# A change to a kernel

A Trainium2 kernel in raw Bass. Each change is traced through the code before it is run; then its result is given, and at the end why.

## The inputs

From the reference program:

~~~python
D_MODEL = 1024
BATCH = 1
SEQ = 256
DEPTH = 4
DEC_BATCH = 8
DEC_SEQ = 1
PAST_LEN = 256
PAGE_SIZE = 128
N_MIXERS = 3
N_LAYERS_A = (DEPTH + 2) // 3
N_LAYERS_B = (DEPTH + 1) // 3
N_LAYERS_C = DEPTH // 3
EPS = 1e-6
A_CHUNK = 128
A_HALF = 3 * D_MODEL
A_GROUPS = 8
A_GROUP_DIM = A_HALF // A_GROUPS
GLA_HEADS = 4
GLA_DK = D_MODEL // 2 // GLA_HEADS
GLA_DV = D_MODEL // GLA_HEADS
GLA_GATE_RANK = 16
GLA_GATE_NORM = 16.0
GLA_CHUNK = 64
GLA_PROJ = 2 * GLA_HEADS * GLA_DK + 2 * GLA_HEADS * GLA_DV + GLA_GATE_RANK
MOBA_HEADS = 16
MOBA_DH = D_MODEL // MOBA_HEADS
MOBA_BLOCK = 256
MOBA_TOPK = 3
MOBA_QBLK = 8
REL_BUCKETS = 32
REL_MAX_DIST = 128
D_FF = -(-8 * D_MODEL // (3 * 256)) * 256
kernel_name = "interleaved_sgu_gla_moba_decoder_step"
~~~

The reference program's inputs, by name, type and shape:

~~~text
x_prompt: float32 [1, 256, 1024]
x_sample: float32 [8, 1, 1024]
cache_k: float32 [1, 20, 128, 16, 64]
cache_v: float32 [1, 20, 128, 16, 64]
page_table: int32 [8, 2]
state_gla: float32 [1, 8, 4, 128, 256]
norm_mix: float32 [4, 1024]
norm_ffn: float32 [4, 1024]
norm_final: float32 [1024]
w_in_a: float32 [2, 1024, 6144]
ln_a_g: float32 [2, 3072]
ln_a_b: float32 [2, 3072]
w_s_a: float32 [2, 8, 128, 128]
b_s_a: float32 [2, 8, 128]
w_out_a: float32 [2, 3072, 1024]
w_in_b: float32 [1, 1024, 3088]
w_gate_b: float32 [1, 16, 512]
b_gate_b: float32 [1, 512]
gn_b: float32 [1, 256]
w_out_b: float32 [1, 1024, 1024]
w_in_c: float32 [1, 1024, 3072]
w_out_c: float32 [1, 1024, 1024]
rel_bias: float32 [32, 16]
w_up: float32 [4, 1024, 5632]
w_down: float32 [4, 2816, 1024]
~~~

## The kernel

This version passes the check below. Parts that the changes do not touch are left out, as marked.

~~~python
from contextlib import ExitStack
import concourse.bass as bass
from concourse import mybir
import numpy as np
F32 = mybir.dt.float32
F32R = mybir.dt.float32r
I32 = mybir.dt.int32
ALU = mybir.AluOpType
ACT = mybir.ActivationFunctionType
AX = mybir.AxisListType
P = 128
D = 1024
DC = D // P
SEQ = 256
# ... lines 15 to 19 left out
HALF = 3 * D
# ... lines 21 to 28 left out
MH, DH = 16, 64
NPAGES = 2
# ... lines 31 to 40 left out
SLOTS = 2
# ... lines 42 to 73 left out
    def did(self, instruction, name):
        assert self.names[self.at] == name, (self.names[self.at], name)
        self.at += 1
        instruction.then_inc(self.sem, 1)
# ... lines 78 to 101 left out
def build(nc, A):
    ph = make_plan()
    with ExitStack() as ctx:
# ... lines 105 to 107 left out
        ps = [allps[:, b, :] for b in range(8)]
# ... lines 109 to 111 left out
        def sb(name, shape, dt=F32):
            size = int(np.prod(shape[1:])) * 4
# ... lines 114 to 116 left out
        def over(name, host, offset, shape, dt=F32):
            start_of[name] = start_of[host] + offset
            return nc.alloc_sbuf_tensor_at(name, shape, dt, offset=start_of[host] + offset)
# ... lines 120 to 133 left out
        ones = sb("ones", [P, SEQ])
        ident = sb("ident", [P, P])
        halves = sb("halves", [P, 2])
        own = sb("own", [P, NSAMP])
# ... lines 138 to 141 left out
        table = sb("table", [1, NSAMP * NPAGES], I32)
# ... lines 143 to 152 left out
        acth = sb("acth", [P, HC, TOK], F32R)
        actl = sb("actl", [P, HC, TOK], F32R)
        feat = sb("feat", [P, HC, TOK])
        vt = sb("vt", [P, NBLK, HALF])
        vts = sb("vts", [NSAMP, HALF])
        assert top[0] <= 229344, top[0]
        TAIL = DC * TOK * 4
        xin = over("xin", "vt", 0, [P, NBLK + 1, D])
        col_rows = over("col_rows", "vt", 4 * 3 * D, [COLS, P])
        ln_rows = over("ln_rows", "vt", 4 * 3 * D + 512, [4 * HC, P])
        yout = over("yout", "acth", 0, [P, NBLK + 1, D])
        xs = over("xs", "feat", TAIL, [P, DC, TOK])
        x_sq = over("x_sq", "feat", 0, [P, DC, TOK])
        ws_nat = over("ws_nat", "acth", 0, [P, GROUPS, P])
        row_sum = over("row_sum", "acth", 4096, [P, GROUPS, P])
        ws_bias = over("ws_bias", "acth", 8192, [P, GROUPS, P])
        ln_shift = over("ln_shift", "actl", HC * (TOK - P) * 4, [P, HC, P])
# ... lines 170 to 182 left out
        v_tok = over("v_tok", "vt", 0, [P, NBLK, GH * DV])
        kd_tok = over("kd_tok", "vt", 12288, [P, NBLK, GH * DK])
        att = over("att", "vt", 16384, [P, GH, NBLK, P])
        att01 = over("att01", "vt", 20480, [P, GH, P])
        rr = over("rr", "vt", 22528, [P, GH, SEQ])
        lk = over("lk", "vt", 26624, [P, GH, SEQ])
        fade = over("fade", "vt", 30720, [P, GH * SEQ])
        ks = over("ks", "vt", 35840, [P, GH, NSAMP])
        ea = over("ea", "vt", 35968, [P, GH, NSAMP])
        v_rows = over("v_rows", "vt", 36096, [DC * NSAMP, P])
        v_flat = over("v_flat", "vt", 36608, [P, NSAMP, DC])
        states_up = over("states_up", "vt", 0, [P, NSAMP // 2, GH, DV])
        s_fin = over("s_fin", "vt", 16384, [P, GH, DV])
        v_row = over("v_row", "vt", 24576, [P, 2, D])
        v_scratch = nc.dram_tensor("sample_values", [NSAMP, D], F32)
        level_mask = over("level_mask", "gs", 0, [P, len(LEVELS), P], I32)
        o_sq = over("o_sq", "tbuf", 0, [P, DC, TOK])
        qz = over("qz", "acth", 0, [P, GH, NSAMP, 32])
        no_q = over("no_q", "acth", 4096, [P, P])
        loga = over("loga", "acth", TAIL, [P, GH, TOK])
        zt = over("zt", "acth", TAIL + 4224, [P, GH, TOK])
        one_step = over("one_step", "acth", TAIL + 8448, [P, GH, SEQ])
        rank_hi = over("rank_hi", "acth", TAIL + 12544, [P, DC, RANK], F32R)
        rank_lo = over("rank_lo", "acth", TAIL + 13056, [P, DC, RANK], F32R)
        gl = over("gl", "acth", TAIL + 13568, [RANK, TOK])
        states = over("states", "actl", TAIL, [P, NSAMP // 2, GH, DV])
        hstd = over("hstd", "actl", 2048, [P, TOK])
        hinv = over("hinv", "actl", 3104, [P, TOK])
        o_tok = over("o_tok", "actl", 4224, [P, DV])
        qk = over("qk", "actl", 5312, [P, GH, NSAMP])
        v_qk = over("v_qk", "actl", 5440, [P, DC, NSAMP])
        o_raw = over("o_raw", "actl", 5696, [P, DC, NSAMP])
        strip = over("strip", "acth", TAIL, [P, MH, 2 * P])
        tail_pages = over("tail_pages", "actl", TAIL, [P, 4, D])
        feat_pages = over("feat_pages", "feat", 2 * TAIL, [P, 2, D])
        q_row = over("q_row", "acth", 0, [P, 2, D])
        sel = over("sel", "tbuf", 0, [QROWS, NSAMP, P], F32R)
# ... lines 220 to 225 stand in the diff
        of_past = over("of_past", "sqsum", 0, [BUCKETS, SEQ + 1])
        sc = over("sc", "sq", 0, [P, NPAGES, P])
        logit = over("logit", "tbuf", 0, [P, 2, 2, 3 * P])
        prob_t = over("prob_t", "xl", 0, [P, 2, 2, 3 * P])
        slog = over("slog", "xl", 6144, [P, SEQ + 1])
        ext = over("ext", "xh", 0, [P, D])
        xh_page = over("xh_page", "xh", 0, [P, D])
        new_qk = over("new_qk", "xh", 4096, [P, DC, NSAMP])
        new_z = over("new_z", "xh", 4352, [P, NSAMP, DC, 2])
        new_own = over("new_own", "xh", 4864, [P, NSAMP])
        new_p = over("new_p", "xh", 4896, [NSAMP, P])
        sp_tok = over("sp_tok", "xh", 5408, [P, NPAGES, NSAMP, 2 * MH])
        scratch = nc.dram_tensor("bias_by_distance", [MH, STRIP + 1], F32)
        raw_landed = [sem(f"raw_landed{s}") for s in range(SLOTS)]
# ... lines 240 to 303 left out
        new_z_made = sem("new_z_made")
# ... lines 305 to 342 left out
        def stream(sp, name):
# ... lines 344 to 354 left out
            if name[0] == "out" and name[1] % 3:
# ... lines 356 to 358 left out
                else:
                    body(0, 0, lambda sp, n: sp_keys(sp, 3 * DC // 2 + n))
                    sp_pages(sp, NPG + 4, NPG + PAGE_SLOTS + 4)
                    sp_pages(sp, NPG + PAGE_SLOTS + 4, 2 * NPG)
# ... lines 363 to 392 left out
        def split_next(eng, name, i, t, half, last=False):
# ... lines 394 to 444 left out
            p0, t0 = at["piece"], at["tile"]
# ... lines 446 to 687 left out
        def scalar_setup(act):
            act.dma_start(ident[:, :], A["c_ident"]).then_inc(const_landed, 16)
            act.dma_start(halves[:, :], A["c_halves"]).then_inc(const_landed, 16)
            act.dma_start(own[:, :], A["c_own"]).then_inc(const_landed, 16)
# ... lines 692 to 694 left out
        def pe_load(pe):
            pe.wait_ge(const_landed, 64)
            pe.wait_ge(cols_landed, 80)
            pe.transpose(TURN[0][:, 0:COLS], col_rows[:, :], ident[0:COLS, 0:COLS]).then_inc(cols_turned, 1)
            pe.wait_ge(in_landed, 32)
            for m in range(DC):
# ... lines 701 to 704 left out
                pe.transpose(bank[:, SEQ:TOK], xin[0:NSAMP, NBLK, m * P:(m + 1) * P],
                             ident[0:NSAMP, 0:NSAMP]).then_inc(tile_made, 1)
# ... lines 707 to 709 left out
        def vector_load(dve):
            dve.memset(eps[:, :], EPS).then_inc(ones_done, 1)
            dve.memset(ones[:, :], 1.0).then_inc(ones_done, 1)
# ... lines 713 to 750 left out
        VS_GROUPS = 5
# ... lines 752 to 758 left out
        def pool_sgu(pool, layer):
            s = sgu_number(layer)
            at = ph[("in", layer)]
            pool.wait_ge(tile_made, 1) if layer == 0 else pool.wait_ge(mm_done, 2 * at["piece"])
# ... lines 763 to 771 left out
            for n, (lo, hi) in enumerate(VS_ROWS):
                sgu_s.wait(pool, (f"row{n}", s))
                pool.dma_start(rows[lo:hi, :], vs_row[0:hi - lo, n, :]).then_inc(vs_stored, 16)
        VS_ROWS = ((0, 5 * HC), (5 * HC, NSAMP * HC))
        def pe_sgu(pe, layer, new_norm):
# ... lines 777 to 796 left out
            for i in range(2 * HC):
# ... lines 798 to 815 left out
                if i == 8:
                    pe.wait_ge(ws_masked, s + 1)
                    pe.wait_ge(rms_done, new_norm + 1)
                    for g in range(GROUPS):
                        pe.transpose(W_BANKS[g // 4][:, (g % 4) * P:(g % 4 + 1) * P], ws_nat[:, g, :],
                                     ident[:, :]).then_inc(ws_turned, 1)
# ... lines 822 to 846 left out
        def vector_sgu(dve, layer):
# ... lines 848 to 850 left out
            did, wv, ws, wt = sgu_v.did, sgu_v.wait, sgu_s.wait, sgu_t.wait
# ... lines 852 to 910 left out
            def gate(c):
# ... lines 912 to 914 left out
                dve.tensor_tensor(u, u, prompt_cols(vt, c), ALU.mult).then_inc(gated, 1)
                if c % 4 == 3 and c < 4 * VS_GROUPS or c >= 4 * VS_GROUPS:
                    lo = c - 3 if c < 4 * VS_GROUPS else c
# ... lines 918 to 985 left out
        def scalar_sgu(act, layer):
# ... lines 987 to 993 left out
            def high(c):
# ... lines 995 to 998 left out
                act.activation(acth[:, c, :], feat[:, c, :], ACT.Copy).then_inc(ah_done, 1)
# ... lines 1000 to 1072 left out
        def pe_final(pe):
            pe.wait_ge(bank_read, LAST + 6)
            for c in range(DC):
                if c == 6:
# ... lines 1077 to 1079 left out
                    for b in range(NBLK + 1):
                        n, side = (P, slice(b * P, b * P + P)) if b < NBLK else (NSAMP, slice(SEQ, TOK))
                        pe.matmul(ps[2][0:n, b:b + 1], sqsum[:, side], ones[:, 0:1], start=True, stop=False,
                                  skip_group_check=True)
# ... lines 1084 to 1090 left out
                pe.transpose(ps[c // 4][0:NSAMP, side], xs[:, c, SEQ:TOK], ident[:, :]).then_inc(tile_made, 1)
# ... lines 1092 to 1165 left out
        def pe_gla_in(pe, new_norm):
            p0, t0, w = IN1["piece"], IN1["tile"], gla_v.wait
            for i in range(3 * DC):
# ... lines 1169 to 1194 left out
                if i == DC:
                    w(pe, "r0")
                    gla_s.wait(pe, "lk")
                    for h in HEADS:
                        for b in range(NBLK):
                            at = (h % 2) * SEQ + b * P
                            mm = pe.matmul(DIAGONAL[h // 2][:, at:at + P], lk[:, h, b * P:(b + 1) * P],
                                           feat[:, h, b * P:(b + 1) * P], start=True, stop=True,
                                           skip_group_check=True)
# ... lines 1204 to 1222 left out
        def level_scores(pe, n):
# ... lines 1224 to 1230 left out
            else:
                for h in HEADS:
                    for b in range(NBLK):
                        at = (h * NBLK + b) * P // 2
                        for k0 in range(0, P, max(2 * m, STRIPE)):
# ... lines 1236 to 1238 left out
                            mm = pe.matmul(SCORES[k0:k0 + keys, at + k0 // 2:at + (k0 + width) // 2]
                                           .rearrange("p (n m) -> p n m", m=m),
                                           lk[:, h, b * P + k0:b * P + k0 + keys], right, start=True, stop=True,
                                           skip_group_check=True, tile_position=(0, k0))
            gla_t.did(mm, f"lv{n}")
        def sample_output(pe, b):
            if b == 0:
                gla_v.wait(pe, "qz")
                pe.matmul(SAMPLE_O[:, 0:DV], no_q[:, :], ones[:, 0:DV], start=True, stop=False,
                          skip_group_check=True)
# ... lines 1249 to 1274 left out
        def prompt_output(pe, h):
# ... lines 1276 to 1279 left out
            if h == 3:
                gla_v.wait(pe, "os")
# ... lines 1282 to 1318 left out
        def vector_gla_in(dve):
            did, wv, ws, wt = gla_v.did, gla_v.wait, gla_s.wait, gla_t.wait
# ... lines 1321 to 1389 left out
        def first_level(dve):
            did, wv, ws = gla_v.did, gla_v.wait, gla_s.wait
# ... lines 1392 to 1409 left out
        def level(dve, n):
            did, wv, wt = gla_v.did, gla_v.wait, gla_t.wait
# ... lines 1412 to 1441 left out
        def sample_sum(dve):
            did, wv, wt = gla_v.did, gla_v.wait, gla_t.wait
# ... lines 1444 to 1467 left out
        def mixed_lo(dve, c, k):
            dve.wait_ge(ah_done, G0["act"] + c + k)
            dve.tensor_tensor(actl[:, c:c + k, :], feat[:, DC + c:DC + c + k, :],
                              acth[:, c:c + k, :].bitcast(F32), ALU.subtract).then_inc(al_done, k)
        def mixed_hi(act, name, c, k):
            gla_v.wait(act, name)
            act.activation(acth[:, c:c + k, :], feat[:, DC + c:DC + c + k, :], ACT.Copy).then_inc(ah_done, k)
        def scalar_gla_in(act):
            did, wv, ws, wt = gla_s.did, gla_v.wait, gla_s.wait, gla_t.wait
            p0, t0 = IN1["piece"], IN1["tile"]
# ... lines 1478 to 1481 left out
            for i in range(3 * DC):
# ... lines 1483 to 1486 left out
                if i == 3:
                    wv(act, "z3")
# ... lines 1489 to 1494 left out
                if i == 6:
                    wv(act, "loga")
# ... lines 1497 to 1499 left out
                if i == DC - 1:
                    act.wait_ge(bank_read, t0 + DC)
                    did(act.activation(lk[:, :, :], feat[:, GH:2 * GH, 0:SEQ], ACT.Copy), "lk")
                    did(act.activation(ks[:, :, :], feat[:, GH:2 * GH, SEQ:TOK], ACT.Copy), "ks")
                if DC <= i < 2 * DC:
                    c = i - DC
                    wt(act, f"tv{c}")
                    did(act.activation(v_tok[:, :, c * P:(c + 1) * P], TURN[c % 2][:, 0:SEQ]
                                       .rearrange("p (b t) -> p b t", b=NBLK), ACT.Copy), f"tv{c}")
                if i == 2 * DC - 1:
                    act.wait_ge(bank_read, t0 + 2 * DC)
                    did(act.activation(v_flat[:, :, :], feat[:, DC:2 * DC, SEQ:TOK]
                                       .rearrange("p c b -> p b c"), ACT.Copy), "vf")
                    wt(act, "so7")
                    did(act.activation(o_tok[:, :], SAMPLE_O[:, 0:DV], ACT.Copy), "otok")
                if i == 2 * DC:
                    wt(act, "ot")
                    did(act.activation(v_rows[:, :], SAMPLE_O[0:DC * NSAMP, VROW_AT:VROW_AT + P], ACT.Copy),
# ... lines 1518 to 1520 left out
                if i == 2 * DC + 1:
                    output_done(act, GH - 1)
                    wv(act, "os")
                    ws(act, "gain")
                    for e in range(2):
                        mm = act.activation(feat[:, DC + e:2 * DC:2, SEQ:TOK], o_raw[:, e:DC:2, :], ACT.Copy,
# ... lines 1527 to 1529 left out
                if i == 2 * DC + 2:
                    wt(act, "hs")
# ... lines 1532 to 1547 left out
        def output_done(act, h):
            gla_t.wait(act, f"o{h}")
            gla_s.wait(act, "gain")
            for e in range(2):
                mm = act.activation(feat[:, DC + 2 * h + e, 0:SEQ], OUTPUTS[h][:, e * SEQ:(e + 1) * SEQ],
                                    ACT.Copy, scale=small[:, 14 + e:15 + e])
# ... lines 1554 to 1557 left out
        def scalar_state(act, m):
            if m == 2:
                for b in range(NBLK):
                    gla_t.wait(act, f"kt{b}")
                    gla_s.did(act.activation(kd_tok[:, b, :], TURN[b][:, :], ACT.Copy), f"kt{b}")
            if m == 4:
                for e in range(2):
                    gla_t.wait(act, f"st{e}")
                    gla_s.did(act.activation(s_fin[:, 2 * e:2 * e + 2, :], (ps[7], ps[5])[e][:, :]
                                             .rearrange("p (h v) -> p h v", h=2), ACT.Copy), f"sf{e}")
        def scalar_sample(act, i, h):
            b = i - 1
            if 0 <= b < NSAMP:
                act.wait_ge(state_landed[b % 4], 16 * (2 + b // 4 + 1))
                state = states_up[:, b % 4, h, :]
                gla_s.did(act.activation(state, state, ACT.Copy, scale=ea[:, h, b:b + 1]), f"sm{b}_{h}")
# ... lines 1574 to 1593 left out
        def sp_raw_states(sp, piece):
            if piece == 5:
                sp.wait_ge(mm_done, 2 * IN1["piece"])
            for b in RAW_STATES.get(piece, ()):
# ... lines 1598 to 1606 left out
        def sp_load_value(sp, b):
            sp.dma_start(v_row[:, b % 2, :], v_scratch.ap()[b:b + 1, :].broadcast_to([P, D]))\
# ... lines 1609 to 1621 left out
                sp_load_sample(sp, piece - 2)
            b, odd = (piece - 8) // 2, piece % 2
            if 0 <= b < NSAMP and not odd:
                sp_store_sample(sp, b)
            if 0 <= b < 4 and odd:
                sp.wait_ge(state_stored[b], 16)
                sp_load_sample(sp, b + 4)
            if piece == 2 * NSAMP + 8:
                for slot in range(4):
                    sp.wait_ge(state_stored[slot], 32)
        M0, IN2 = ph[("mix", 2)], ph[("in", 2)]
        NPG = NSAMP * NPAGES
        MP = MH // 2
        moba_v = Steps(sem("moba_vector"),
# ... lines 1636 to 1671 stand in the diff
            n -= NPG
            return n if n < PAGE_SLOTS + 4 else n % 4
        def page_of(n):
            if n < NPG:
                return n
            turn, group = (n - NPG) // 4, (n - NPG) % 4
            return NPAGES * (2 * group + turn // NPAGES) + turn % NPAGES
        def load_page(eng, n):
            page = page_of(n)
            cache = A["cache_k"] if n < NPG else A["cache_v"]
            number = eng.value_load(table[0:1, page:page + 1], min_val=0, max_val=NPOOL - 1)
            eng.dma_start(page_slot(n), cache[0][bass.ds(number, 1), :, :, :]
                          .rearrange("a p h d -> p (a h d)"))\
                .then_inc(keys_landed[n % PAGE_SLOTS] if n < NPG else values_landed[value_place(n)], 16)
# ... lines 1686 to 1688 left out
        def pool_moba(pool):
# ... lines 1690 to 1702 left out
            pool.dma_start(A["k_new_prompt"][0, 0].rearrange("(b p) h d -> p b (h d)", p=P),
                           vt[:, :, D:2 * D]).then_inc(k_stored, 16)
            store(pool, A["k_new_sample"][0].rearrange("b o h d -> (b o) (h d)"), vts[:, D:2 * D])
            pool.wait_ge(mm_done, 2 * ph[("out", 2)]["piece"])
            pool.memset(sp_tok[:, :, :, :], 0.0).then_inc(new_z_made, 1)
# ... lines 1708 to 1710 left out
            pool.tensor_tensor(new_z[:, :, :, :], new_qk[:, :, :].rearrange("p c b -> p b c").unsqueeze(3)
                               .broadcast_to([P, NSAMP, DC, 2]),
                               halves[:, :].unsqueeze(1).unsqueeze(1).broadcast_to([P, NSAMP, DC, 2]), ALU.mult)\
                .then_inc(new_z_made, 1)
            pool.wait_ge(unturned, 2 * (IN2["turn"] + 2 * DC))
            store(pool, A["v_new_prompt"][0, 0].rearrange("(b p) h d -> p b (h d)", p=P),
                  vt[:, :, 2 * D:3 * D])
            store(pool, A["v_new_sample"][0].rearrange("b o h d -> (b o) (h d)"), vts[:, 2 * D:3 * D])
# ... lines 1719 to 1729 left out
        def sp_pages(sp, first, last):
            for n in range(first, last):
                if n < NPG + PAGE_SLOTS:
                    sp.wait_ge(keys_multiplied, n - PAGE_SLOTS + 1)
                elif n == NPG + PAGE_SLOTS:
                    sp.wait_ge(mm_done, 2 * IN2["piece"] + 3 * DC)
                elif n == NPG + PAGE_SLOTS + 1:
                    sp.wait_ge(keys_summed, NPG)
                elif n < NPG + PAGE_SLOTS + 4:
# ... lines 1739 to 1745 left out
        LATE_SPLITS = {3 + n: (IN2["piece"] + 3 * DC // 2 + n // 2, n % 2) for n in range(2 * SLOTS)}
# ... lines 1747 to 1749 left out
        def pe_score(pe, k):
            for e in range(2):
                r = slice(DH * e, DH * e + DH)
                pe.matmul(SB[:, e, 0:SEQ], feat[r, k, P:SEQ], feat[r, DC + k, 0:SEQ],
                          start=True, stop=True, skip_group_check=True)
                mm = pe.matmul(SB[:, e, SEQ:SEQ + P], feat[r, k, 0:P], feat[r, DC + k, 0:P],
                               start=True, stop=True, skip_group_check=True)
            moba_t.did(mm, f"s{k}")
        def vector_logits(dve, k):
# ... lines 1759 to 1762 left out
            for n, (lo, hi) in enumerate(BLOCKS):
                for e in range(2):
                    moba_v.did(dve.tensor_tensor_reduce(
                        out=logit[:, i, e, lo:hi], in0=SB[:, e, lo:hi], in1=by_key(2 * k + e, hi - lo),
                        op0=ALU.add, op1=ALU.min, scale=-1.0, scalar=FAR,
                        accum_out=softs[:, i, 0, n, e:e + 1]), f"l{'ab'[n]}{k}_{e}")
        def scalar_exps(act, k):
            i = k % 2
            for n, (lo, hi) in enumerate(BLOCKS):
                for e in range(2):
                    moba_v.wait(act, f"l{'ab'[n]}{k}_{e}")
                    moba_s.did(act.activation(logit[:, i, e, lo:hi], logit[:, i, e, lo:hi], ACT.Exp,
# ... lines 1775 to 1777 left out
        def pe_heads(pe, new_norm):
            t0, p0, q0 = IN2["tile"], IN2["piece"], IN2["turn"]
            def turn(m):
# ... lines 1781 to 1787 left out
                for b in range(NBLK):
                    pe.transpose(out[:, b * P:(b + 1) * P], src[:, b * P:(b + 1) * P], ident[:, :])
                pe.transpose(out[0:NSAMP, SEQ:SEQ + P], src[:, SEQ:TOK], ident[:, :]).then_inc(turned, 1)
            for i in range(3 * DC):
# ... lines 1792 to 1805 left out
                if i == 5:
                    pe.wait_ge(rinv_done, IN2["norm"])
                    for b in range(NBLK + 1):
                        n = P if b < NBLK else NSAMP
                        mm = pe.matmul(TURN2[1][0:n, b:b + 1], rinv[:, b * P:b * P + n], ident[:, 0:1],
                                       start=True, stop=True, skip_group_check=True)
# ... lines 1812 to 1822 left out
                if i in SPREAD_AT:
# ... lines 1824 to 1827 left out
                    for e in range(2):
                        mm = pe.matmul(QB[:, e, :], sel[:, b, :], q_split[:, e * 512:(e + 1) * 512], start=True,
                                       stop=True, skip_group_check=True)
# ... lines 1831 to 1869 left out
        def key_scores(dve, n):
            b = n // NPAGES
            dve.wait_ge(keys_landed[n % PAGE_SLOTS], 16 * (n // PAGE_SLOTS + 1))
            dve.wait_ge(q_ready, b + 1)
            dve.tensor_tensor(prod[:, n % 2, :], page_slot(n), q_row[:, b % 2, :], ALU.mult)\
                .then_inc(keys_multiplied, 1)
            dve.wait_ge(keys_multiplied, n + 1)
            dve.tensor_reduce(sc[:, n % NPAGES, b * MH:(b + 1) * MH], prod[:, n % 2, :]
                              .rearrange("p (h d) -> p h d", h=MH), AX.X, ALU.add)\
                .then_inc(keys_summed, 1)
        def scalar_heads(act):
            p0, q0, t0 = IN2["piece"], IN2["turn"], IN2["tile"]
            def finish_turn(m):
                act.wait_ge(turned, q0 + m - DC + 1)
                bank, side = TURN2[m % 2], slice(m * P, (m + 1) * P)
                if m < 2 * DC:
                    act.activation(vt[:, :, side], bank[:, 0:SEQ].rearrange("p (b t) -> p b t", b=NBLK),
                                   ACT.Copy).then_inc(unturned, 1)
                    act.activation(vts[:, side], bank[0:NSAMP, SEQ:SEQ + P], ACT.Copy).then_inc(unturned, 1)
                    return
                for b in range(NBLK):
                    mm = act.activation(vt[:, b, side], bank[:, b * P:(b + 1) * P], ACT.Copy,
                                        scale=rinv_t[:, b:b + 1])
                mm.then_inc(unturned, 1)
                act.activation(vts[:, side], bank[0:NSAMP, SEQ:SEQ + P], ACT.Copy,
                               scale=rinv_t[0:NSAMP, NBLK:NBLK + 1]).then_inc(unturned, 1)
            scalar_rms(act, IN2["norm"] - 1)
            for i in range(3 * DC):
                p, half, slot = p0 + i // 2, i % 2, i // 2 % SLOTS
                if i == DC:
                    act.wait_ge(bank_read, t0 + DC)
                    act.activation(q_copies[:, :, :, :], feat[:, 0:DC, SEQ:TOK].unsqueeze(2)
                                   .broadcast_to([P, DC, QROWS // NSAMP, NSAMP]), ACT.Copy)\
# ... lines 1903 to 1907 left out
                if i == 6:
                    act.wait_ge(rinv_turned, 1)
                    act.activation(rinv_t[:, 0:NBLK], TURN2[1][:, 0:NBLK], ACT.Copy)
                    act.activation(rinv_t[0:NSAMP, NBLK:NBLK + 1], TURN2[1][0:NSAMP, NBLK:NBLK + 1], ACT.Copy)\
                        .then_inc(rinv_t_done, 1)
                    act.wait_ge(rinv_t_done, 1)
                if i == 4:
                    act.activation(sel[:, :, :], ident[0:QROWS, 0:NSAMP].unsqueeze(2)
                                   .broadcast_to([QROWS, NSAMP, P]), ACT.Copy).then_inc(sel_made, 1)
                    act.wait_ge(sel_made, 1)
                    act.activation(sel[LO_ROW:QROWS, :, :], ident[LO_ROW:QROWS, LO_ROW:QROWS].unsqueeze(2)
                                   .broadcast_to([NSAMP, NSAMP, P]), ACT.Copy).then_inc(sel_made, 1)
                if i == DC:
                    for e in range(2):
                        act.wait_ge(q_turned, 4 * e + 4)
                        act.activation(q_split[:, e * 4 * P:(e + 1) * 4 * P], QB[0:QROWS, e, :], ACT.Copy)\
                            .then_inc(q_copied, 1)
                if i >= 2 * DC:
# ... lines 1926 to 1928 left out
                    act.activation(gbuf[:, i % BANKS, :], ps[i % BANKS][:, 0:TOK], ACT.Copy)\
                        .then_inc(v_read, 1)
                if i in SPREAD_AT:
                    b = SPREAD_AT[i]
                    act.wait_ge(q_spread, b + 1)
                    need(act, keys_multiplied, NPAGES * (b - 1))
                    act.activation(q_row[:, b % 2, :], QB.rearrange("p e d -> p (e d)"), ACT.Copy)\
# ... lines 1936 to 1947 left out
        def pe_moba(pe):
            did, wv, ws = moba_t.did, moba_v.wait, moba_s.wait
            def sample_values(r):
                if r == 0:
                    pe.wait_ge(v_read, DC)
                    wv(pe, "np")
                    ws(pe, "spt1")
                    for e in range(2):
                        pe.matmul(ACC[:, e, :], new_p[:, :],
                                  vts[:, 2 * D + e * 512:2 * D + (e + 1) * 512], start=True,
                                  stop=False, skip_group_check=True)
                for e in range(2):
                    for g in range(4):
                        n = NPG + 4 * r + g
                        b, pg = page_of(n) // NPAGES, page_of(n) % NPAGES
                        if e == 0:
                            pe.wait_ge(values_landed[value_place(n)], 16 * (r // 3 + 1))
                        q = slice(32 * g, 32 * g + 32)
                        mm = pe.matmul(ACC[q, e, :], sp_tok[:, pg, b, :],
                                       page_slot(n)[:, e * 512:(e + 1) * 512],
                                       start=False, stop=(r == 3), skip_group_check=True,
                                       tile_position=(0, 32 * g))
                did(mm, f"pv{r}")
            for k in range(MP + 2):
                if 1 <= k < MP - 1:
                    wv(pe, f"lb{k}_1")
                    pe_score(pe, k + 1)
                if k == 0:
# ... lines 1976 to 1982 stand in the diff
                                       own[:, :], start=True, stop=True, skip_group_check=True)
                    did(mm, "os")
                if 1 <= k <= MP:
                    g = k - 1
                    wv(pe, f"nb{g}")
                    if g:
                        ws(pe, f"pt{g - 1}")
                    for e in range(2):
                        for t in range(3):
# ... lines 1992 to 2016 stand in the diff
                        pr = prob_t[:, g % 2, e, :]
                        pe.matmul(out[r, 0:P], v[0], pr[:, SEQ:SEQ + P], start=True,
                                  stop=True, skip_group_check=True)
                        pe.matmul(out[r, P:SEQ], v[0], pr[:, 0:P], start=True, stop=False,
                                  skip_group_check=True)
                        mm = pe.matmul(out[r, P:SEQ], v[1], pr[:, P:SEQ], start=False,
# ... lines 2023 to 2028 stand in the diff
                                          slog[:, pg * P:(pg + 1) * P], ident[:, :])
                    did(mm, "spt")
                    wv(pe, "own")
                    did(pe.transpose(MISC[0:NSAMP, 384:512], new_own[:, :], ident[:, :]), "pnt")
        def vector_moba(dve):
            did, wt, ws = moba_v.did, moba_t.wait, moba_s.wait
# ... lines 2035 to 2041 stand in the diff
                if 1 <= k <= MP:
                    g, i = k - 1, (k - 1) % 2
                    ws(dve, f"eb{g}_1")
                    did(dve.reciprocal(softs[:, i, 2, :, :], softs[:, i, 1, :, :]), f"ri{g}")
                    moba_v.wait(dve, f"ri{g}")
                    for n, (lo, hi) in enumerate(BLOCKS):
# ... lines 2048 to 2056 stand in the diff
                    did(dve.tensor_scalar(slog[:, :], slog[:, :], small[:, 2:3], None, ALU.mult),
                        "spn")
# ... lines 2059 to 2076 stand in the diff
                                          head_of[:, :].unsqueeze(2).broadcast_to([P, MH, DH]), ALU.mult),
                        "ext")
            dve.wait_ge(ah_done, M0["act"] + DC)
            dve.tensor_tensor(actl[:, 0:DC, SEQ:TOK], OS[:, 0:DC * NSAMP]
# ... lines 2081 to 2102 stand in the diff
                if 1 <= k <= MP:
                    g = k - 1
                    wt(act, f"t{g}")
                    if g >= 2:
                        wt(act, f"o{g - 2}")
                    did(act.activation(prob_t[:, g % 2, :, :], TB[:, :, 0:3 * P], ACT.Copy), f"pt{g}")
# ... lines 2109 to 2115 stand in the diff
                            sp_tok[:, :, e::2, MH * e:MH * e + MH],
                            MISC[:, 0:SEQ].rearrange("p (g b e h) -> p g b e h", g=NPAGES, e=2, h=MH)
                            [:, :, :, e, :], ACT.Copy), f"spt{e}")
        block = ctx.enter_context(nc.Block())
        @block.sync
        def _(sp):
            sp_input(sp)
            for layer in range(DEPTH):
                for kind in ("in", "out", "up", "down"):
                    stream(sp, (kind, layer))
            sp_final(sp)
        @block.gpsimd
        def _(pool):
            pool_setup(pool)
# ... lines 2130 to 2195 left out
def _constants():
    s, t = np.arange(P)[:, None], np.arange(P)[None, :]
    masks = [(s // (2 * m) == t // (2 * m)) & (s % (2 * m) < m) & (t % (2 * m) >= m)
             for m in LEVELS[1:]] + [s == t]
    def buckets(dist):
        exact = BUCKETS // 2
        far = np.maximum(dist, exact).astype(np.float32)
        large = exact + (np.log(far / exact) / np.float32(np.log(MAXDIST / exact))
                         * (BUCKETS - exact)).astype(np.int32)
        bucket = np.where(dist < exact, dist, np.minimum(large, BUCKETS - 1))
        return (np.arange(BUCKETS)[:, None] == bucket[None]) & (dist >= 0)[None]
    f = np.float32
    return {
        "c_ident": np.eye(P, dtype=f),
        "c_halves": (np.arange(P)[:, None] // DH == np.arange(2)[None]).astype(f),
        "c_own": (np.arange(P)[:, None] // MH == np.arange(NSAMP)[None]).astype(f),
        "c_head_of": (np.arange(P)[:, None] % MH == np.arange(MH)[None]).astype(f),
        "c_masks": np.stack(masks, 1).astype(np.int32),
        "c_of_strip": buckets(np.arange(STRIP) - (P - 1)).astype(f),
        "c_of_past": buckets(SEQ - np.arange(SEQ + 1)).astype(f),
# ... lines 2216 to 2220 left out
_OUTS = [("y_prompt", (1, SEQ, D)), ("y_sample", (NSAMP, 1, D)),
# ... lines 2222 to 2225 left out
def kernel(**inputs):
# ... lines 2227 to 2230 left out
    for name, a in [(n, inputs[n]) for n in _INS] + list(_constants().items()):
        a = np.ascontiguousarray(a)
# ... lines 2233 to 2240 left out
~~~

## The check

Each version is built for the chip and then run in the instruction-level simulator with its race detector on. The run must end, and the outputs must be finite and agree with the reference within bounds. A version can fail by a data race, a semaphore race, a deadlock, NaN or inf, wrong values, a read of memory that it has not written, or a refusal by the build. The simulator fills memory that was never written with NaN and refuses most reads of bytes that still belong to an earlier tile.

## Change 1, to the kernel above

~~~diff
--- before.py
+++ after.py
@@ -220,6 +220,7 @@
         q_split = over("q_split", "vts", 0, [QROWS, D], F32R)
         q_copies = over("q_copies", "gbuf", 0, [P, DC, QROWS // NSAMP, NSAMP])
         prod = over("prod", "actl", 0, [P, 2, D])
+        late_page = over("late_page", "actl", TAIL - 4 * D, [P, D])
         relb = over("relb", "gs", 0, [BUCKETS, NSAMP, MH])
         of_strip = over("of_strip", "gs", 512, [BUCKETS, STRIP + 1])
         rows = over("rows", "gs", 2048, [MH, STRIP + 1])
@@ -1636,36 +1637,36 @@
                        ["rows", "rowneg"]
                        + [n for k in range(MP + 2) for n in (
                            ([f"l{n}{k}_{e}" for n in "ab" for e in range(2)] if k < MP else [])
-                           + (["smx"] if k == 2 else [])
+                           + (["smx"] if k == 3 else [])
                            + ([f"ri{k - 1}", f"na{k - 1}", f"nb{k - 1}"] if 1 <= k <= MP else [])
-                           + {2: ["sri", "spn", "own"], 3: ["np"]}.get(k, [])
+                           + {3: ["sri", "spn", "own"], 4: ["np"]}.get(k, [])
                            + ([f"lo{k - 3}"] if k >= 3 else [])
-                           + (["ext"] if k == MP - 1 else []))])
+                           + (["ext"] if k == MP else []))])
         moba_s = Steps(sem("moba_scalar"),
                        [n for k in range(MP + 3) for n in (
                            ([f"hi{k - 3}"] if k >= 3 else [])
                            + ([f"{n}{k}_{e}" for n in ("ea", "eb") for e in range(2)] if k < MP else [])
-                           + (["sex"] if k == 2 else [])
+                           + (["sex"] if k == 3 else [])
                            + ([f"pt{k - 1}"] if 1 <= k <= MP else [])
-                           + (["spt0", "spt1"] if k == 2 else []))])
+                           + (["spt0", "spt1"] if k == 3 else []))])
         moba_t = Steps(sem("moba_tensor"),
                        ["rows", "s0"] + [n for k in range(MP + 2) for n in (
                            ([f"s{k + 1}"] if k + 1 < MP else [])
-                           + {0: ["bs"], MP: ["os"]}.get(k, [])
+                           + {0: ["bs"], MP + 1: ["os"]}.get(k, [])
                            + ([f"t{k - 1}"] if 1 <= k <= MP else [])
-                           + (["zn", "sct"] if k == 1 else [])
-                           + ([f"pv{k - 3}"] if 3 <= k < 7 else [])
+                           + ([f"pv{k - 4}"] if 4 <= k < 8 else [])
                            + ([f"o{k - 2}"] if k >= 2 else [])
-                           + (["spt", "pnt"] if k == 2 else []))])
+                           + {2: ["zn", "sct"], 3: ["spt", "pnt"]}.get(k, []))])
         keys_multiplied = sem("keys_multiplied")
         keys_summed = sem("keys_summed")
         SB, ACC, MISC, TB = allps[:, 0:2, :], allps[:, 2:4, :], ps[4], allps[:, 6:8, :]
-        OB = [ps[5][:, 0:SEQ], ps[4][:, 0:SEQ]]
+        OB = [ps[4 if g % 2 and g >= 3 else 5][:, 0:SEQ] for g in range(MP)]
+        OB_BEFORE = {1: 0, 2: 1, **{g: g - 2 for g in range(4, MP)}}
         OS = ps[3]
         BLOCKS = ((0, SEQ), (SEQ, SEQ + P))
         def page_slot(n):
             if NPG + PAGE_SLOTS <= n < NPG + PAGE_SLOTS + 4:
-                return (xh_page[:, :], prod[:, 1, :], vt[:, 0, D:2 * D], vt[:, 1, D:2 * D])[n % 4]
+                return (xh_page[:, :], late_page[:, :], vt[:, 0, D:2 * D], vt[:, 1, D:2 * D])[n % 4]
             n = n % (4 if n >= NPG + PAGE_SLOTS else PAGE_SLOTS)
             return vt[:, n, 0:D] if n < 2 else feat_pages[:, n - 2, :] if n < 4 else tail_pages[:, n - 4, :]
         def value_place(n):
@@ -1976,7 +1977,7 @@
                     pe.wait_ge(unturned, 2 * (IN2["turn"] + 2 * DC - 1))
                     did(pe.matmul(MISC[:, 0:SEQ + 1], relb[:, :, :].rearrange("p b h -> p (b h)"),
                                   of_past[:, :], start=True, stop=False, skip_group_check=True), "bs")
-                if k == MP:
+                if k == MP + 1:
                     wv(pe, "ext")
                     for c in range(DC):
                         mm = pe.matmul(OS[:, c * NSAMP:(c + 1) * NSAMP], ext[:, c * P:(c + 1) * P],
@@ -1992,25 +1993,16 @@
                             mm = pe.transpose(TB[:, e, t * P:(t + 1) * P],
                                               logit[:, g % 2, e, t * P:(t + 1) * P], ident[:, :])
                     did(mm, f"t{g}")
-                if k == 1:
-                    pe.wait_ge(new_z_made, 2)
-                    did(pe.matmul(MISC[:, SEQ:SEQ + 1], new_z[:, :, :, :].rearrange("p b c e -> p (b c e)"),
-                                  ones[:, 0:1], start=False, stop=True, skip_group_check=True), "zn")
-                    pe.wait_ge(keys_summed, NPG)
-                    for pg in range(NPAGES):
-                        mm = pe.matmul(MISC[:, pg * P:(pg + 1) * P], sc[:, pg, :], ident[:, :],
-                                       start=False, stop=True, skip_group_check=True)
-                    did(mm, "sct")
-                if 3 <= k < 7:
-                    sample_values(k - 3)
+                if 4 <= k < 8:
+                    sample_values(k - 4)
                 if 2 <= k < MP + 2:
                     g = k - 2
                     ws(pe, f"pt{g}")
                     if g == 0:
                         pe.wait_ge(unturned, 2 * (IN2["turn"] + 2 * DC))
-                    if g >= 2:
-                        wv(pe, f"lo{g - 2}")
-                    out = OB[g % 2]
+                    if g in OB_BEFORE:
+                        wv(pe, f"lo{OB_BEFORE[g]}")
+                    out = OB[g]
                     for e in range(2):
                         h, r = 2 * g + e, slice(DH * e, DH * e + DH)
                         v = [vt[:, b, 2 * D + h * DH:2 * D + (h + 1) * DH] for b in range(NBLK)]
@@ -2023,6 +2015,15 @@
                                        stop=True, skip_group_check=True)
                     did(mm, f"o{g}")
                 if k == 2:
+                    pe.wait_ge(new_z_made, 2)
+                    did(pe.matmul(MISC[:, SEQ:SEQ + 1], new_z[:, :, :, :].rearrange("p b c e -> p (b c e)"),
+                                  ones[:, 0:1], start=False, stop=True, skip_group_check=True), "zn")
+                    pe.wait_ge(keys_summed, NPG)
+                    for pg in range(NPAGES):
+                        mm = pe.matmul(MISC[:, pg * P:(pg + 1) * P], sc[:, pg, :], ident[:, :],
+                                       start=False, stop=True, skip_group_check=True)
+                    did(mm, "sct")
+                if k == 3:
                     wv(pe, "spn")
                     for pg in range(NPAGES):
                         mm = pe.transpose(MISC[:, pg * P:(pg + 1) * P],
@@ -2035,7 +2036,7 @@
             for k in range(MP + 3):
                 if 1 <= k < MP:
                     vector_logits(dve, k)
-                if k == 2:
+                if k == 3:
                     wt(dve, "sct")
                     did(dve.tensor_reduce(small[:, 0:1], MISC[:, 0:SEQ + 1], AX.X, ALU.max, negate=True),
                         "smx")
@@ -2048,9 +2049,9 @@
                         inverse = softs[:, i, 2, n, :].unsqueeze(2).broadcast_to([P, 2, hi - lo])
                         did(dve.tensor_tensor(logit[:, i, :, lo:hi], logit[:, i, :, lo:hi], inverse,
                                               ALU.mult), f"n{'ab'[n]}{g}")
-                if k == 1:
+                if k == 2:
                     key_scores(dve, NPG - 1)
-                if k == 2:
+                if k == 3:
                     ws(dve, "sex")
                     did(dve.reciprocal(small[:, 2:3], small[:, 1:2]), "sri")
                     moba_v.wait(dve, "sri")
@@ -2059,18 +2060,18 @@
                     moba_v.wait(dve, "spn")
                     did(dve.tensor_scalar(new_own[:, :], own[:, :], slog[:, SEQ:SEQ + 1], None,
                                           ALU.mult), "own")
-                if k == 3:
+                if k == 4:
                     ws(dve, "spt1")
                     did(dve.tensor_copy(new_p[:, :], MISC[0:NSAMP, 384:512]), "np")
                 if 3 <= k < MP + 2:
                     c = k - 3
                     ws(dve, f"hi{c}")
-                    did(dve.tensor_tensor(actl[:, c, 0:SEQ], OB[c % 2], acth[:, c, 0:SEQ].bitcast(F32),
+                    did(dve.tensor_tensor(actl[:, c, 0:SEQ], OB[c], acth[:, c, 0:SEQ].bitcast(F32),
                                           ALU.subtract), f"lo{c}")
-                if k in LATE_SPLITS:
-                    piece, half = LATE_SPLITS[k]
+                if k - 1 in LATE_SPLITS:
+                    piece, half = LATE_SPLITS[k - 1]
                     split_lo(dve, 2 * piece + half + 1, piece % SLOTS, half, KC)
-                if k == MP - 1:
+                if k == MP:
                     wt(dve, "pv3")
                     did(dve.tensor_tensor(ext[:, :].rearrange("p (h d) -> p h d", h=MH),
                                           ACC[:, :, :].rearrange("p e (h d) -> p (e h) d", d=DH),
@@ -2081,22 +2082,22 @@
                               .rearrange("p (c b) -> p c b", c=DC),
                               acth[:, 0:DC, SEQ:TOK].bitcast(F32), ALU.subtract).then_inc(al_done, DC - 1)
             ws(dve, f"hi{DC - 1}")
-            dve.tensor_tensor(actl[:, DC - 1, 0:SEQ], OB[(DC - 1) % 2], acth[:, DC - 1, 0:SEQ].bitcast(F32),
+            dve.tensor_tensor(actl[:, DC - 1, 0:SEQ], OB[DC - 1], acth[:, DC - 1, 0:SEQ].bitcast(F32),
                               ALU.subtract).then_inc(al_done, 1)
         def scalar_moba(act):
             did, wt, wv = moba_s.did, moba_t.wait, moba_v.wait
             for k in range(MP + 3):
+                if k >= 3:
+                    c = k - 3
+                    wt(act, f"o{c}")
+                    did(act.activation(acth[:, c, 0:SEQ], OB[c], ACT.Copy), f"hi{c}")
                 if k == MP + 1:
                     wt(act, "os")
                     act.activation(acth[:, 0:DC, SEQ:TOK], OS[:, 0:DC * NSAMP]
                                    .rearrange("p (c b) -> p c b", c=DC), ACT.Copy).then_inc(ah_done, DC)
-                if k >= 3:
-                    c = k - 3
-                    wt(act, f"o{c}")
-                    did(act.activation(acth[:, c, 0:SEQ], OB[c % 2], ACT.Copy), f"hi{c}")
                 if 1 <= k < MP:
                     scalar_exps(act, k)
-                if k == 2:
+                if k == 3:
                     wv(act, "smx")
                     did(act.activation(slog[:, :], MISC[:, 0:SEQ + 1], ACT.Exp, bias=small[:, 0:1],
                                        accum_out=small[:, 1:2]), "sex")
@@ -2109,7 +2110,7 @@
                 if k in LATE_SPLITS:
                     piece, half = LATE_SPLITS[k]
                     split_hi(act, 16 * (piece // 2 + 1), 2 * (piece - SLOTS) + half + 1, piece % SLOTS, half, KC)
-                if k == 2:
+                if k == 3:
                     wt(act, "pnt")
                     for e in range(2):
                         did(act.activation(
~~~

### Trace

1. Hunks in order.
 - `late_page`: `actl` bytes TAIL-4096 = 4352 to 8448 (TAIL = 8·264·4 = 8448).
 - Step lists: `smx/sri/spn/own`, `sex`, `spt0/1`, `spt`, `pnt` go to k=3; `zn/sct` to k=2; `np` to k=4; `pv{r}` to k=r+4; `ext` to k=MP=8; `os` to k=9.
 - `OB`: eight entries over PSUM banks 5 and 4; `OB_BEFORE` holds the reuse waits. `page_slot` uses `late_page` for page n=25.
 - PE: matching moves, with `zn/sct` now after `o0`.
 - DVE: `key_scores(dve, NPG - 1)` to k=2; `split_lo` one trip later; `lo` uses `OB[c]`.
 - ACT: `hi` goes ahead of the `os` copy; the softmax and `spt` copies go to k=3.

2. Step order, since `did` asserts names. PE at k=2: `s3`, `t1`, `o0`, `zn`, `sct`; the list gives the same. k=3: `s4`, `t2`, `o1`, `spt`, `pnt`. k=7: `t6`, `pv3`, `o5`. k=8: `t7`, `o6`. k=9: `os`, `o7`. DVE k=3: logits, `smx`, `ri2/na2/nb2`, `sri/spn/own`, `lo0`; k=8: `ri7..nb7`, `lo5`, `ext`. ACT k=3: `hi0`, exps, `sex`, `pt2`, `spt0/1`. All agree with the lists, so no assertion fires.

3. Bank map. `4 if g % 2 and g >= 3 else 5` gives 5,5,5,4,5,4,5,4 for g=0..7. `OB_BEFORE` is {1:0, 2:1, 4:2, 5:3, 6:4, 7:5}. On bank 5, o1 waits lo0, o2 waits lo1, o4 waits lo2, o6 waits lo4. On bank 4, o5 waits lo3 and o7 waits lo5. Each `lo{c}` waits `hi{c}`, so ACT and DVE reads of the bank are serial and both precede the next PE write.

4. Does o3, with no entry, strike `MISC` in bank 4? The last MISC readers are `spt1` (ACT, k=3) and `np` (DVE, k=4). `sample_values(0)` at PE k=4 does `wv(pe, "np")` and `ws(pe, "spt1")`, before o3 at k=5. Closed there. The Trainium skill's PSUM page says a `first_mm` matmul clears written-bits over the whole bank in its quadrants. The open `bs`→`zn`→`sct` accumulation in bank 4 must therefore see no other start in between: o0 (k=2) and o1 (k=3) are in bank 5, and o3 comes later. This is why g=1 was moved to bank 5.

5. MISC at k=3: `smx` waits `sct`; `sex` waits `smx`; `spt` waits `spn`, which follows `sex` through `sri`; `pnt` waits `own`; ACT waits `pnt` before the `spt` copies; `np` waits `spt1`. No two engines meet in bank 4.

6. `late_page` written too early? It overlays `prod[:, 1]` from 4352 to 8192 and the end of row 7. Page 25 is loaded after `sp.wait_ge(keys_summed, NPG)`, and the last writer and reader of `prod[:, 1]`, `key_scores(15)`, signals that value at DVE k=2. Bytes 8192..8448 lie in old `actl` row 7; page 24's wait on `mm_done` at 2·piece+24 covers the previous matmul readers. `tail_pages` starts at 8448, exactly where it ends.

7. Overwritten too early? Page 25 is turn (25-16)//4 = 2, read by `pv2` at PE k=6. Rows of `actl` are 1056 bytes: row 3 is 3168..4224, below 4352; row 4 begins at 4224 and overlaps. `lo4` waits `hi4`, which waits `o4`, issued after `pv2` at k=6; the Trainium skill's TensorE page says matmuls complete in program order, and both count on `moba_t`. `lo3` could precede `pv2`, yet it ends under 4352, whereas the old place at 4096 would have been hit. The sample columns are written after `os`, later still.

8. `q_row` lies on `acth` bytes 0..8192, and `sct` no longer precedes o0. Can `hi0` overwrite it while key 15 multiplies? Key 15 has b=7 and reads `q_row[:, 1]`, bytes 4096..8192. `hi0..hi2` write up to 3136. `hi3` (3168..4192) is the first to overlap; on ACT it follows `sex`, which needed `smx`, `sct` and `keys_summed` = 16. Closed. The other half, b=6, has left the multiply before `nb0` on DVE, and o0 depends on that through t0 and pt0.

9. Other overlays: `xh_page` (page 24) is read by `pv2`; `ext` over the same bytes waits `pv3`. `new_p` is written at k=4 before its only reader `pv0`. `os` writes bank 3 after `ext` has read `ACC`. ACT reads it after `os`; DVE waits `ah_done` before reading it.

10. Cycle over k? k=2: `sct` waits DVE key 15, after `nb1`, which needs only `eb1_1`. k=3: DVE needs `sct`, `eb2_1`, `sex`; ACT needs `o0`, `lb3_1`, `smx`, then `t2`; PE reaches `t2` before `o1`'s wait for `lo0`, and `lo0` needs only `hi0`. k=4: `t3` waits `nb3`, ahead of `np` on DVE; `np` needs `spt1`; then o2 waits `lo1`, which waits `hi1`. Middle trip k=6: t5, pv2, o4 waiting lo2. Last: `os` needs `ext`, DVE k=8, needing `pv3` of PE k=7; o7 needs `lo5`, DVE k=8 before `ext`. ACT k=9 takes `hi6` (o6, PE k=8), then `os`; k=10 takes `hi7`. No cycle appears.

11. Weights. ACT still runs `split_hi` at k=3..6, and its k=3 call now precedes `spt0/1`. If its raw piece were loaded behind pages 28..31, which presumably need `pv0`, the chain `pv0`←`np`←`spt1`←`split_hi` would close a cycle. In `stream`, `body(0, 0, ...)` stands before both `sp_pages` calls, suggesting the pieces go first; the body's lines and the page waits are left out, so this stays a residual risk. `split_lo` at k=4..7 follows its `split_hi` by a trip and uses the same arguments through `k - 1`.

12. Forecast: every shifted step keeps its producer ahead of it, and the bank rotation carries the needed waits. The riskiest new access is page 25 in `late_page`, closed by `lo4` reaching back to `pv2` through `hi4` and o4. The left-out weight order is the one doubt, a deadlock if anything. A pass is expected.

Verdict before the run: it passes the check (chance of passing: 77 in 100).

### Result

The version passed the check. It also gave the right result on a Trainium2 chip.

## Why change 1 passed

A near version failed with a data race:

~~~text
RaceCondition: Single-core race (core 0)
WRITE(actl_83) without proper synchronization with prior op READ(prod_148) which is PE instruction #6914, but this WRITE is only synchronized with PE instructions through #6902.
Prior Instruction I-10100 :  PE Matmult wait:S[values_landed9]>=16 out=[dt.float32@banks_set+132096:[[4096, 32], [1, 512]]] in=[dt.float32@prod_148_set+1024:[[2048, 128], [1, 512]], dt.float32@sp_tok_163_set+96:[[512, 128], [1, 32]]] start_tensor_calc=False stop_tensor_calc=False tile_size=(128, 32) tile_position=(0, 32) 
[cut]
~~~

From that version to this one:

~~~diff
--- before.py
+++ after.py
@@ -221,4 +221,5 @@
         q_copies = over("q_copies", "gbuf", 0, [P, DC, QROWS // NSAMP, NSAMP])
         prod = over("prod", "actl", 0, [P, 2, D])
+        late_page = over("late_page", "actl", TAIL - 4 * D, [P, D])
         relb = over("relb", "gs", 0, [BUCKETS, NSAMP, MH])
         of_strip = over("of_strip", "gs", 512, [BUCKETS, STRIP + 1])
@@ -1666,5 +1667,5 @@
         def page_slot(n):
             if NPG + PAGE_SLOTS <= n < NPG + PAGE_SLOTS + 4:
-                return (xh_page[:, :], prod[:, 1, :], vt[:, 0, D:2 * D], vt[:, 1, D:2 * D])[n % 4]
+                return (xh_page[:, :], late_page[:, :], vt[:, 0, D:2 * D], vt[:, 1, D:2 * D])[n % 4]
             n = n % (4 if n >= NPG + PAGE_SLOTS else PAGE_SLOTS)
             return vt[:, n, 0:D] if n < 2 else feat_pages[:, n - 2, :] if n < 4 else tail_pages[:, n - 4, :]
~~~

The place most likely to break is page 25's storage, because the change moves `pv2` from trip 5 to trip 6.

The near version kept page 25 in `prod[:, 1, :]`, bytes 4096 to 8192 of `actl`. Row 3 of `actl` starts at 3168, and `lo3` writes 3168 to 4192, so 96 bytes overlap. `lo3` waits `hi3`, which waits `o3` (PE trip 5). The message's read is page 25 in group 1 of `pv2`: `values_landed9`, offset 1024 elements, tile column 32. From #6902, likely the last matmul of `o3`, four `s7` matmuls, six `t5` transposes and two `pv2` matmuls lead to #6914. Nothing ordered `lo3` after it.

Before the change the same overlap stood, but `pv2` ran in trip 5 ahead of `o3`, so `lo3` covered it.

`late_page` starts at `TAIL - 4 * D` = 4352, above row 3's end at 4224. The first row to touch it is row 4, and `lo4` waits `hi4`, which waits `o4`, issued after `pv2` in trip 6. The deciding rule comes from the code's wait chain and the message; the Trainium skill adds that matmuls complete in program order.

The trace in hindsight. The forecast was right. Step 7 decided it: it placed row 3 at 3168 to 4224, noted that `lo3` could precede `pv2`, that the old place at 4096 would have been hit, and that `lo4` reaches back to `pv2` through o4. That is the near version's race. One reason in step 4 is false: `sct` closes the `bs`, `zn`, `sct` accumulation at PE k=2, before o1 at k=3, so that accumulation is not why g=1 moved to bank 5. In bank 4, o1 would overwrite `MISC` with nothing ordering it after `sex`, which reads the scores there, and `spt`, issued after o1 in the same trip, would overwrite o1's output before `hi1` reads it. The placement that step 4 checked is right. Step 11 rested on left-out lines and a guess about pages 28 to 31; the pass settles that no deadlock arises there. Step 8's account of the half with b=6 rests on left-out issue places of the earlier `key_scores` calls, and the pass shows no race there.

To carry over. When a software pipeline step moves by a trip, recompute for each overlaid buffer which later write first touches its bytes, and check that this write's wait chain still reaches a step issued after the buffer's last reader.
